# A change to a kernel

A Trainium2 kernel in raw Bass. Each change is traced through the code before it is run; then its result is given, and at the end why.

## The inputs

From the reference program:

~~~python
D_MODEL = 1024
BATCH = 1
SEQ = 512
DEPTH = 2
N_MEM = 256
NORM_EPS = 1e-6
NEG_INF = -1e30
ATTN_BLOCK = 128
LRU_WIDTH = 1024
LRU_BLOCKS = 16
LRU_BLOCK_DIM = LRU_WIDTH // LRU_BLOCKS
CONV_WIDTH = 4
LRU_C = 8.0
LRU_A_MIN = 0.9
LRU_A_MAX = 0.999
DIL_GROUPS = ((128, 1), (512, 4), (2048, 16))
DIL_HEADS = 4
DIL_HEAD_DIM = 128
DIL_WIDTH = DIL_HEADS * DIL_HEAD_DIM
DIL_QKV = len(DIL_GROUPS) * DIL_WIDTH
MEM_HEADS = 4
MEM_HEAD_DIM = 64
MEM_WIDTH = MEM_HEADS * MEM_HEAD_DIM
NSA_HEADS = 16
NSA_KV_GROUPS = 2
NSA_HEADS_PER_GROUP = NSA_HEADS // NSA_KV_GROUPS
NSA_HEAD_DIM = 64
NSA_WIDTH = NSA_HEADS * NSA_HEAD_DIM
NSA_KV = NSA_KV_GROUPS * NSA_HEAD_DIM
CMP_BLOCK = 32
CMP_STRIDE = 16
SLC_BLOCK = 64
SLC_TOP_N = 8
WIN_SIZE = 512
PHI_HIDDEN = 256
SEL_FORCE = 1e6
N_EVEN = (DEPTH + 1) // 2
N_ODD = DEPTH // 2
HAWK_IN_SPLITS = (LRU_WIDTH, LRU_WIDTH, DIL_QKV, DIL_QKV, DIL_QKV, DIL_WIDTH, MEM_WIDTH, MEM_WIDTH)
HAWK_IN = sum(HAWK_IN_SPLITS)
MEM_LEN = 256
def setup_inputs(seed=0):
    out = dict(first_inputs(seed))
    for name, value in second_inputs(seed + 1).items():
        if name != "x":
            out[name + "_2"] = value
    return out
def setup_inputs(seed=0):
    import zlib
    import numpy as np
    out = dict(_drawn_inputs(seed))
    spreads = {}
    factors = {'hawk_norm': 5.693,
     'hawk_gate_a_b': 8.0,
     'hawk_gate_x_b': 8.0,
     'hawk_mem_norm': 8.0,
     'nsa_norm': 7.273,
     'nsa_pe_k': 8.0,
     'nsa_pe_v': 2.949,
     'nsa_mem_norm': 8.0,
     'mem_2': 3.609,
     'lambda_q1_2': 4.649,
     'lambda_k1_2': 4.924,
     'lambda_q2_2': 8.0,
     'lambda_k2_2': 6.804,
     'diff_subln_g_2': 38.924,
     'w_mem_kv_2': 3.529,
     'w_br_mem_2': 3.528,
     'router_bias_2': 6.895}
    for name, (base, spread) in spreads.items():
        noise = np.random.default_rng([zlib.crc32(name.encode()), seed]).standard_normal(out[name].shape)
        drawn = base * np.exp(spread * noise) if base else spread * noise
        out[name] = __import__('jax').numpy.asarray(drawn.astype(out[name].dtype))
    for name, factor in factors.items():
        out[name] = (out[name] * factor).astype(out[name].dtype)
    return out
~~~

## The kernel

This version passes the check below. Parts that the changes do not touch are left out, as marked.

~~~python
import itertools
from collections import namedtuple
from contextlib import ExitStack, contextmanager
import concourse.bass as bass
import numpy as np
from concourse import mybir
F32 = mybir.dt.float32
F32R = mybir.dt.float32r
I32 = mybir.dt.int32
ALU = mybir.AluOpType
ACT = mybir.ActivationFunctionType
AX_X = mybir.AxisListType.X
P = 128
BANK = 512
SEQ = 512
TT = SEQ // P
D = 1024
DK = D // P
N_MEM = 256
MT = N_MEM // P
# ... lines 21 to 26 left out
DIL_GROUPS, DIL_HEADS, DIL_HD = 3, 4, 128
# ... lines 28 to 30 left out
NSA_COLS = dict(q=0, kc=1024, vc=1152, ks=1280, vs=1408, kw=1536, vw=1664, gates=1792, z=1840, qm=2864, zm=3120)
NSA_HEADS, NSA_GROUPS, NSA_HD = 16, 2, 64
# ... lines 33 to 36 left out
IN2 = dict(q=0, k=1024, v=2048, cb=3072, cc=3584, cu=4096, qm=4608, gates=5120)
DA_HEADS, DA_V = 8, 128
MEM2_HEADS, MEM2_HD = 4, 128
CONV2 = 512
N_EXPERTS, N_EGROUPS, PER_GROUP, D_FF = 16, 4, 4, 512
# ... lines 42 to 50 left out
def bag(**values):
    return namedtuple("Names", list(values))(**values)
class Chip:
    late = None
    ps = ident = columns = w_slots = col = fetched = n_fetched = early = n_early = expert_fetched = router_loaded = mem_inv = None
# ... lines 56 to 59 left out
        base, _, n = name.partition("*")
# ... lines 61 to 80 left out
def flat(ap):
    return ap.rearrange("p a b -> p (a b)")
def one(t, index, parts=slice(0, P)):
    return t[parts, bass.ds(index, 1), :].rearrange("p a b -> p (a b)")
def pairs(eng, n, first=0):
# ... lines 86 to 94 left out
def as_r(ap):
    t = ap.tensor
    if t.name not in rounded_views:
        nc, offset = places[t.name]
        rounded_views[t.name] = nc.alloc_sbuf_tensor_at(f"{t.name}_r", list(t.shape), F32R, offset=offset)
    return bass.AP(rounded_views[t.name], ap.offset, ap.ap)
# ... lines 101 to 103 left out
    return bag(hi=sb(f"{name}_hi", [P, k, n]), lo=sb(f"{name}_lo", [P, k, n]))
def three_passes(pe, out, left, right, start, stop):
    pe.matmul(out, as_r(left[1]), as_r(right[0]), start=start, stop=False)
    pe.matmul(out, as_r(left[0]), as_r(right[1]), start=False, stop=False)
    return pe.matmul(out, as_r(left[0]), as_r(right[0]), start=False, stop=stop)
def idle_products(pe, m, n, bank=7):
    for _ in range(n):
# ... lines 111 to 115 left out
def weight_part(m, slot):
    w = m.w_slots[slot]
    return w[:, 0:4, :], w[:, 4:8, :]
def rows_of(w, k0, ks, col, n):
    return w[k0 * P:(k0 + ks) * P, col:col + n].rearrange("(k p) n -> p k n", p=P)
HEAD_SIGNALS = ("head_loaded*2", "head_rounded", "head_split")
def head_start(m, w, col, hi, lo, ks, product, second, y=(), free=None, at=(), spans=None):
    spans = spans or [(0, col, 512)]
    def loads(place, first, ks):
        return [(k // 2, place[:, k:min(k + 2, ks), to:to + n], rows_of(w, first + k, min(2, ks - k), c, n)) for k in (0, 2) for to, c, n in spans]
    return bag(hi=hi, lo=lo, ks=ks, product=product, y=y, free=free, at=at, loaded=16 * len(spans), loads=loads(lo, 0, ks),
               second=loads(weight_part(m, 1)[1], *second))
def load_head(sp, s, head):
    for i, dst, src in head.loads:
# ... lines 130 to 132 left out
def round_head(act, s, head, rows=None):
    for n, (raw, hi) in enumerate(head_rows(head)):
        if rows is None or n in rows:
            if n >= len(head.y):
                act.wait_ge(s.head_loaded[(n - len(head.y)) // 2], head.loaded)
            act.activation(as_r(hi), raw, ACT.Copy).then_inc(s.head_rounded, 1)
def split_head(dve, s, head, rows=None):
    for n, (raw, hi) in enumerate(head_rows(head)):
        if rows is None or n in rows:
            dve.wait_ge(s.head_rounded, n + 1)
            dve.tensor_tensor(as_r(raw), raw, as_r(hi).bitcast(F32), ALU.subtract).then_inc(s.head_split, 1)
# ... lines 144 to 146 left out
def start_second(sp, m, head):
    for i, dst, src in head.second:
        sp.dma_start(dst, src).then_inc(m.early[i], 16)
        m.n_early[i] += 16
# ... lines 151 to 155 left out
def column_products(m, hi, lo, x):
    def product(pe, k):
        for j in range(4):
            mm = three_passes(pe, m.ps[:, j * BANK:(j + 1) * BANK], (hi[:, k, j * P:(j + 1) * P], lo[:, k, j * P:(j + 1) * P]),
                              (x.hi[:, k, :], x.lo[:, k, :]), k == 0, False)
        return mm
    return product
def token_products(m, hi, lo, y, y_hi):
    def product(pe, k):
        for t in range(TT):
            toks = slice(t * P, (t + 1) * P)
            mm = three_passes(pe, m.ps[:, t * BANK:(t + 1) * BANK], (y_hi[k][:, toks], y[k][:, toks]), (hi[:, k, :], lo[:, k, :]), k == 0, False)
        return mm
# ... lines 169 to 176 left out
def projection(nc, m, xT, jobs, ahead=False, head=None, beside=None, angles=None, rider=None, leave=None, early=False):
    ps = m.ps
    Chunk = namedtuple("Chunk", "job c per tile low turn wn read")
    plan, tiles, lows, turns, weighted, read = [], 0, 0, 0, 0, 0
# ... lines 181 to 201 left out
    left = final if leave else None
# ... lines 203 to 206 left out
        cols = BANK if job["kind"] in "MG" else job.get("ntok", SEQ) if job["kind"] == "T" else job["width"]
        at = (first_bank(n) + j) * BANK
        return ps[:, at:at + cols]
    def products(pe, n, j, slot, ks=range(4)):
        job = plan[n].job
        x, (hi, lo) = job.get("x", xT), (head.hi, head.lo) if head and n == 0 and slot == 0 else weight_part(m, slot)
        bank = (first_bank(n) + j) * BANK
        kind, col, w, first_col, toks_of = job["kind"], j * P, job["width"], 0, [j]
# ... lines 215 to 217 left out
        for at, t in enumerate(toks_of if kind == "N" else [0]):
# ... lines 219 to 343 left out
                        job["product"](pe, bank_of(n, j), j).then_inc(s.tile_ready, 1)
# ... lines 345 to 406 left out
                    job["take"](act, bank_of(n, j), c, j).then_inc(s.tile_taken, 1)
# ... lines 408 to 423 left out
        return bag(product=lambda pe, j: products(pe, left, j, 1), take=lambda act, j: job["take"](act, bank_of(left, j), c, j),
                   at=leave)
def take_T(dst, func=ACT.Copy, first=0, per=4, scale=1.0):
    return lambda act, bank, c, j: act.activation(dst[:, per * c + (first + j), :], bank, func, scale=scale)
def take_N(dst, func=ACT.Copy, width=512):
# ... lines 429 to 444 left out
    return bag(g=sb("norm_gain", [P, D]), b=sb("norm_shift", [P, D]), scratch=sb("norm_rows", [P, TT, D]), dump=sb("norm_squares", [P, 2, D]),
               sums=sb("sums", [P, TT, 2]), opened=sb("opened", [P, 1]),
               **{n: sb(n, [P, TT]) for n in ("minus_mean", "squares", "var", "root", "inv")})
# ... lines 448 to 488 left out
def output_product(nc, m, yT, w, x, head, y_hi, rescale=1.0, rider=None, norm=None, rms=None):
# ... lines 490 to 497 left out
            sums, var, root, inv = (sb(n, [P, TT]) for n in ("sums", "var", "root", "inv"))
            opened = sb("opened", [P, 1])
        before = t_.scratch[:, TT - 1, :] if norm else None
# ... lines 501 to 553 left out
                def product(t, k):
                    toks = slice(t * P, (t + 1) * P)
                    bank = 4 * n + t
                    return three_passes(pe, m.ps[:, bank * BANK:(bank + 1) * BANK],
                                        (y_hi[k0 + k][:, toks], yT[k0 + k][:, toks]), (w_hi[:, k, :], w_lo[:, k, :]),
                                        k0 + k == 0, k0 + k == K - 1)
# ... lines 560 to 710 left out
    return bag(pieces=running(len(u["pieces"]) for u in units),
               chunks=running(len(u["chunks"]) for u in units),
               dve_copies=running(sum(c["by"] == "dve" for c in u["chunks"]) for u in units),
               act_copies=running(sum(c["by"] == "act" for c in u["chunks"]) for u in units),
               products=running(u.get("products") is not None for u in units),
               closed=running(u["closes"] for u in units),
               scaled=running(len(u["pieces"]) if u["scales"] else 0 for u in units),
               mixed=running(len(u["pieces"]) if u["mixes"] else 0 for u in units))
def piece(mms, at, n, col, stat=0, parts=1, ready=None):
    return bag(mms=mms, at=at, n=n, col=col, stat=stat, parts=parts, ready=ready)
def unit(kind, pieces, chunks, closes=True, scales=True, mixes=False, **more):
    return dict(more, kind=kind, pieces=pieces, chunks=chunks, closes=closes, scales=scales, mixes=mixes)
def column_attention(nc, m, units, n_sets, lag, n_buf, n_slots, mode, tables=None, finish_by="dve", minus_lam=None,
                     zero_rows=(), zeros=None, loads=(), idle=(), head=None, n_keys=2, cmp_scores=None, carry=None):
    ps = m.ps
# ... lines 726 to 728 left out
    room = [flat(w[:, :, :]) for w in m.w_slots]
    width = 1280
# ... lines 731 to 736 left out
        places_ = [room[b // 3][:, (b % 3) * width:(b % 3 + 1) * width] for b in range(min(6, n_buf + n_keys))]
        for _ in range(n_buf + n_keys - 6):
            places_.append(sb("more_scores", [P, width])[:, :])
        e_of, by_key = places_[:n_buf], places_[n_buf:]
        ntop, total, wt = (sb(x, [P, n_slots, 16 if quads else TT]) for x in ("minus_top", "total", "weight"))
        cmp_keys = sb("cmp_by_key", [P, 2, SEQ]) if quads else None
# ... lines 743 to 746 left out
        def e(k, p):
            return e_of[k % n_buf][:, p.col:p.col + p.n]
        def score_ap(p):
            return ps[:, p.at:p.at + p.n]
        def key_place(k, c):
            u = units[k]
            if u["kind"] == "cmp":
                return cmp_keys[:, u["quad"] % 2, :]
            return by_key[k % n_keys][:, c["dst"]:c["dst"] + c["n"]]
# ... lines 756 to 887 left out
                    link(dve.tensor_tensor(e(k, p), score_ap(p), u["table"], ALU.add))
# ... lines 889 to 895 left out
                        dve.tensor_tensor_reduce(e(k, p), score_ap(p), u["tables"][n], -1.0, 3.0e38, ALU.add, ALU.min,
                                                 nt[:, p.stat:p.stat + 1]).then_inc(s.scanned, 1)
# ... lines 898 to 936 left out
            def mix(k):
                if units[k]["mixes"]:
                    for n, p in enumerate(units[k]["pieces"]):
                        dve.wait_ge(s.scaled, cnt.scaled[k] + n + 1)
                        dve.scalar_tensor_tensor(out=e(k - 1, p), in0=e(k - 1, p), scalar=wt[:, (k - 1) % n_slots, p.stat:p.stat + 1],
                                                 in1=e(k, p), op0=ALU.mult, op1=ALU.add).then_inc(s.mixed, 1)
            def copy(k):
                for n, c in enumerate(units[k]["chunks"]):
                    if c["by"] == "dve":
                        dve.wait_ge(s.turned, cnt.chunks[k] + n + 1)
                        if keys_left(k):
                            dve.wait_ge(s.multiplied, keys_left(k))
                        dve.tensor_copy(key_place(k, c), ps[:, c["at"]:c["at"] + c["n"]]).then_inc(s.copied_dve, 1)
            def finish(k):
                if units[k].get("finish") and finish_by == "dve":
                    dve.wait_ge(s.multiplied, cnt.products[k + 1])
                    units[k]["finish"](dve, ps[:, units[k]["out"] * BANK:(units[k]["out"] + 1) * BANK]).then_inc(s.out_taken, 1)
# ... lines 954 to 990 left out
            def copy(k):
                for n, c in enumerate(units[k]["chunks"]):
                    if c["by"] == "act":
                        act.wait_ge(s.turned, cnt.chunks[k] + n + 1)
                        if keys_left(k):
                            act.wait_ge(s.multiplied, keys_left(k))
                        act.activation(key_place(k, c), ps[:, c["at"]:c["at"] + c["n"]], ACT.Copy).then_inc(s.copied_act, 1)
            def finish(k):
                if units[k].get("finish") and finish_by == "act":
                    act.wait_ge(s.multiplied, cnt.products[k + 1])
                    units[k]["finish"](act, ps[:, units[k]["out"] * BANK:(units[k]["out"] + 1) * BANK]).then_inc(s.out_taken, 1)
# ... lines 1002 to 1061 left out
CAUSAL_COL = (0, 128, 384, 768)
CAUSAL_KEYS = (0, 512, 1024, 896)
CAUSAL_ORDER = ((0, 2), (2, 2), (1, 3), (3, 4))
def causal_chunks(base, first="dve", second="dve", third="act"):
    def turns(j):
        return [(CAUSAL_COL[t] + j * P, base + CAUSAL_KEYS[j] + (t - j) * P) for t in range(j, TT)]
    return [dict(by=first, at=base, n=512, dst=0, turns=turns(0)),
            dict(by=second, at=base + 512, n=512, dst=512, turns=turns(1) + turns(3)),
            dict(by=third, at=base + 1024, n=256, dst=1024, turns=turns(2))]
def causal_pieces(m, score_mms):
    return [piece(score_mms(m.ps[:, CAUSAL_AT[t]:CAUSAL_AT[t] + (t + 1) * P], t), CAUSAL_AT[t], (t + 1) * P, CAUSAL_COL[t], t, 1, ready)
            for t, ready in CAUSAL_ORDER]
def causal_tables(row):
    return [row[:, SEQ - (t + 1) * P:SEQ] for t, _ in CAUSAL_ORDER]
def causal_products(keys, value_of):
    return [(value_of(j), keys[:, CAUSAL_KEYS[j]:CAUSAL_KEYS[j] + (TT - j) * P], j * P, (TT - j) * P) for j in range(TT)]
# ... lines 1078 to 1181 left out
        def product(pe, bank, j):
            c = 2 * p + j // 2
            return pe.matmul(bank, blocks[j % 2][:, c, :], xc[:, c, :], start=True, stop=True)
# ... lines 1185 to 1187 left out
        def take(act, bank, c, j):
            c = 2 * p + j // 2
            dst, bias = ((rate, gab), (gi, gxb))[j % 2]
            return act.activation(dst[:, 2 * (p % 2) + j // 2, :], bank, ACT.Sigmoid, bias=bias[:, c:c + 1])
# ... lines 1192 to 1408 left out
        def _(pool):
            for t in blank:
                pool.memset(t[:, :, :, :], 0.0)
# ... lines 1412 to 1436 left out
        def _(act):
            for k in range(2 * DK):
                act.wait_ge(s.turned, full(k))
                to, g = (xT, gain) if k < DK else (memT, mem_gain)
                act.activation(as_r(to.hi[:, k % DK, :]), place(k), ACT.Copy, scale=g[:, k % DK:k % DK + 1]).then_inc(s.taken, 1)
        @block.vector
        def _(dve):
            for k in range(2 * DK):
                dve.wait_ge(s.taken, full(k))
                to, g = (xT, gain) if k < DK else (memT, mem_gain)
                dve.scalar_tensor_tensor(out=as_r(to.lo[:, k % DK, :]), in0=place(k), scalar=g[:, k % DK:k % DK + 1],
                                         in1=as_r(to.hi[:, k % DK, :]).bitcast(F32), op0=ALU.mult, op1=ALU.subtract).then_inc(s.split, 1)
        @block.gpsimd
        def _(pool):
            for t in blank:
                pool.memset(t[:, :, :, :], 0.0)
# ... lines 1453 to 1478 left out
                def value(j, tile=tile):
                    return v[:, j, tile * P:(tile + 1) * P]
# ... lines 1481 to 1499 left out
    def take(act, bank):
        for g in range(NSA_GROUPS):
            for h in range(2):
                n = SEQ - shift * h
                ins = act.activation(dst[64 * h:64 * h + 64, g, 0:n], bank[64 * g:64 * g + 64, shift * h:SEQ], ACT.Copy)
        return ins
# ... lines 1506 to 1538 left out
            def turn(i):
                pe.wait_ge(s.sums_taken, i + 1)
                for h in range(2):
                    n = 2 * i + h
                    pe.transpose(m.ps[:, (4 + n) * BANK:(4 + n) * BANK + rows], sums[0:rows, i, h * P:(h + 1) * P],
                                 m.ident[0:rows, 0:rows]).then_inc(s.turned, 1)
# ... lines 1545 to 1568 left out
        def _(pool):
            pool.memset(tables.zeros[:, :], 0.0)
# ... lines 1571 to 1640 left out
    def take(act, bank, c, j):
        for n, dst in enumerate((vs, vw)):
            act.activation(dst[:, j, :, 64:128], bank[:, n * P:(n + 1) * P].rearrange("p (g d) -> p g d", g=NSA_GROUPS), ACT.Copy)
        return act.activation(gates[:, j, :], bank[:, 2 * P:2 * P + 3 * NSA_HEADS], ACT.Sigmoid)
# ... lines 1645 to 1703 left out
def nsa_attention(nc, m, a, qs, ks, kw, k_cmp, vs, vw, v_cmp, gates, yT, moe, tables, memory, head):
    causal, cmp_tab, zeros = tables
    with Tensors(nc) as sb:
# ... lines 1707 to 1709 left out
        for q in range(NSA_HEADS // 4):
# ... lines 1711 to 1718 left out
            for h0 in (4 * q, 4 * q + 2):
                for b, (k_, v_) in enumerate(((ks, vs), (kw, vw))):
                    def products(even_keys, odd_keys, cmp_keys, h0=h0, b=b, v_=v_, g=g, q=q):
# ... lines 1722 to 1725 left out
                    for h in (h0, h0 + 1):
                        unit_of[h, b] = len(units)
                        more = dict(products=products, paired=True, out=6 + (h // 2) % 2, first=b == 0,
                                    finish=(lambda dve, bank, n=h // 2: gated_by(yT)(dve, bank, n)) if b else None) if h > h0 else {}
                        units.append(unit(
                            "table", head=h, opens=b == 0, gate=gates[:, :, 3 * h + b + 1],
                            tables=causal_tables(rows[:, h % 4, :]),
# ... lines 1733 to 1742 left out
        tables = dict(n=NSA_HEADS, build=build, build_quad=build_quad, n_rows=4, free=lambda head, cnt: cnt.pieces[unit_of[head - 4, 1] + 1],
# ... lines 1744 to 1746 left out
def tables_rider(sb, m, a):
# ... lines 1748 to 1751 left out
    memT, minus_lam = m.late.memT, m.late.minus_lam
# ... lines 1753 to 1766 left out
    def sync_tables(sp, s):
        sp.dma_start(pos[:, :], a["positions_2"].partition_broadcast(P)).then_inc(s.tables_loaded, 16)
        sp.dma_start(freq[:, :], a["rope_freq"]).then_inc(s.tables_loaded, 16)
        for i, name in enumerate(("q1", "q2", "k1", "k2")):
            for layer in range(2):
                sp.dma_start(lam[:, i, layer, :], a[f"lambda_{name}_2"][layer:layer + 1, :].partition_broadcast(P)).then_inc(s.tables_loaded, 16)
# ... lines 1773 to 1791 left out
    def act(eng, s):
        for k in range(DK):
            eng.wait_ge(s.mem_turned, k + 1)
            eng.activation(as_r(memT.hi[:, k, :]), m.ps[:, bank_of(k):bank_of(k) + N_MEM], ACT.Copy).then_inc(s.mem_taken, 1)
        eng.wait_ge(s.dots_ready, 2)
        eng.activation(flat(ex[:, :, :]), flat(dots[:, :, :]), ACT.Exp).then_inc(s.dots_exped, 1)
# ... lines 1798 to 1802 left out
    def link(dve, s, ins):
        counts["step"] += 1
        ins.then_inc(s.table_step, 1)
        dve.wait_ge(s.table_step, counts["step"])
# ... lines 1807 to 1811 left out
    def angle(dst, quarter):
        def run(dve, s):
# ... lines 1814 to 1819 left out
            src = posf[:, :]
            for c in (c1, c2, c3):
                link(dve, s, dve.scalar_tensor_tensor(out=dst, in0=turns[:, :], scalar=-c, in1=src, op0=ALU.mult, op1=ALU.add))
                src = dst
# ... lines 1824 to 1828 left out
    def finish_lambdas(dve, s):
        dve.wait_ge(s.dots_exped, 1)
        link(dve, s, dve.tensor_tensor(dots[:, 0, :], ex[:, 1, :], ex[:, 0, :], ALU.subtract))
        for layer in range(2):
            init = 0.8 - 0.6 * float(np.exp(-0.3 * layer))
            dve.tensor_scalar(minus_lam[:, layer:layer + 1], dots[:, 0, layer:layer + 1], -init, None, ALU.add)
# ... lines 1835 to 1837 left out
                part(dve, s)
        return run
    return bag(names=("mem_loaded", "tables_loaded", "mem_turned", "mem_taken", "mem_split", "dots_ready", "dots_exped", "table_step",
                      "reduced"),
# ... lines 1842 to 1866 stand in the diff
    dve.tensor_tensor(z[:, :, 2:], cc[:, :, :], cu[:, :, :], ALU.mult).then_inc(step, 1)
    yield
    dve.wait_ge(step, 2)
    for j in range(3):
        if j:
            dve.wait_ge(step, 2 + K * j)
        for k in range(K):
# ... lines 1874 to 1877 left out
                ins = dve.scalar_tensor_tensor(out=yT[:, k, :], in0=z[:, k, j:j + SEQ], scalar=col, in1=yT[:, k, :],
                                               op0=ALU.mult, op1=ALU.add)
            ins.then_inc(step, 1)
        yield
# ... lines 1882 to 1888 stand in the diff
        pieces += [(q, True, 0, False), (q, True, 4, True)]
        K = branches[b].tiles
        pieces += [(q, False, k, k + 4 == K) for k in range(0, K, 4)]
    last_of = {(q, gate): r for r, (q, gate, k0, last) in enumerate(pieces) if last}
    with Tensors(nc) as sb, stage(nc, "weights_loaded*2", "early_rounded", "rounded", "y_split", "weights_split", "read", "gated",
                                  "multiplied", "added", "picker_ready", "squared", "summed", "norm_step", "rooted", "spread",
                                  "normed", "chooser_ready", "inv_rounded", "inv_split", *HEAD_SIGNALS) as (block, s):
        sig = sb("sig", [P, 4, SEQ])
        prod = sb("prod", [P, 2, SEQ])
        y_hi = [sb("branch_hi", [P, b.tiles, SEQ]) for b in branches]
# ... lines 1899 to 1908 left out
        def _(sp):
            for r, (q, gate, k0, last) in enumerate(pieces):
# ... lines 1911 to 1918 left out
                if gate:
                    src = rows_of(w_gates, k0, 4, branches[b].gate * D + n * 512, 512)
                else:
                    src = rows_of(branches[b].w, k0, 4, n * 512, 512)
                sp.dma_start(weight_part(m, r % 2)[1], src).then_inc(
# ... lines 1924 to 1928 left out
        def _(pe):
            def norm_sums():
# ... lines 1931 to 1936 left out
            def norm_spread(heads, q):
                pe.wait_ge(s.inv_split, 1)
                pe.wait_ge(s.chooser_ready, 2)
                pe.wait_ge(s.multiplied, 4 * q)
                for part in (inv, inv_hi):
                    for h in heads:
                        rows, bank = slice(32 * (h % 4), 32 * (h % 4) + 32), (4 + h % 4) * BANK
                        mm = pe.matmul(m.ps[:, bank:bank + BANK], as_r(chooser[rows, h, :]), as_r(part[rows, :]), start=part is inv, stop=part is inv_hi)
                        if part is inv_hi:
                            mm.then_inc(s.spread, 1)
            for r, (q, gate, k0, last) in enumerate(pieces):
# ... lines 1948 to 1960 stand in the diff
                pe.wait_ge(s.weights_split, r)
                if gate:
                    right_hi, right_lo = xT.hi, xT.lo
# ... lines 1964 to 1970 stand in the diff
                        pe.wait_ge(s.gated if gate else s.multiplied, 4 * (q - 1) + j + 1)
                    bank = (j if gate else 4 + j) * BANK
                    for k in range(4):
# ... lines 1974 to 1977 left out
            begin_head(pe, s, next_head)
        @block.gpsimd
        def _(pool):
            pool.memset(picker[:, :, :], 0.0).then_inc(s.picker_ready, 1)
            pool.wait_ge(s.picker_ready, 1)
            pool.memset(flat(picker[:, :, :])[:, 0:64:33], 1.0).then_inc(s.picker_ready, 1)
        @block.scalar
        def _(act):
# ... lines 1986 to 1999 stand in the diff
                for j in range(4):
                    act.wait_ge(s.read, 4 * last_of[q, True] + j + 1)
                    if q:
                        act.wait_ge(s.multiplied, 4 * (q - 1) + j + 1)
                    act.activation(sig[:, j, :], m.ps[:, j * BANK:(j + 1) * BANK], ACT.Sigmoid).then_inc(s.gated, 1)
            act.wait_ge(s.added, 8)
            round_head(act, s, next_head)
        @block.vector
        def _(dve):
            counts = [0, 0]
            def invert():
                dve.wait_ge(s.summed, DA_HEADS)
                dve.tensor_scalar(var, m.ps[:, 4 * BANK:5 * BANK], 1.0 / P, LN_EPS, ALU.mult, ALU.add).then_inc(s.norm_step, 1)
                dve.wait_ge(s.rooted, 1)
                dve.reciprocal(inv[:, :], root).then_inc(s.norm_step, 1)
                dve.wait_ge(s.norm_step, 2)
                refine_rsqrt(dve, s.norm_step, 2, var, inv[:, :], root)
                dve.tensor_scalar(inv[:, :], inv[:, :], norm.factor, None, ALU.mult).then_inc(s.norm_step, 1)
                dve.wait_ge(s.norm_step, 6)
                split(dve, inv_hi[:, :], inv[:, :], s.inv_rounded, 1, s.inv_split)
            def scale_heads(heads):
# ... lines 2021 to 2025 left out
                dve.wait_ge(s.normed, heads[-1] + 1)
# ... lines 2027 to 2032 left out
            def split_weights(r):
                dve.wait_ge(s.weights_loaded[r % 2], 16 * ((r + 1) // 2))
# ... lines 2035 to 2040 left out
            def merge(q):
                n, b = steps[q]
                for j in range(4):
# ... lines 2044 to 2046 left out
                    to = prod[:, j % 2, :] if b else dst
                    dve.tensor_tensor(to, sig[:, j, :], m.ps[:, (4 + j) * BANK:(5 + j) * BANK], ALU.mult).then_inc(s.multiplied, 1)
                    if b:
                        dve.wait_ge(s.multiplied, 4 * q + j + 1)
# ... lines 2051 to 2054 left out
            merge_after = {min(last_of[q, False] + 1, len(pieces) - 1): q for q in range(len(steps) - 1)}
            for r, (q, gate, k0, last) in enumerate(pieces):
                if r == 0:
                    continue
# ... lines 2059 to 2067 stand in the diff
                        scale_heads(range(4))
                if r in merge_after:
                    merge(merge_after[r])
                    if merge_after[r] == 1:
                        scale_heads(range(4, DA_HEADS))
            split_head(dve, s, next_head)
# ... lines 2074 to 2077 left out
def round_piece(act, hi, raw, done):
    act.activation(as_r(flat(hi)), flat(raw), ACT.Copy).then_inc(done, 1)
def split_piece(dve, hi, raw, done):
    dve.tensor_tensor(as_r(flat(raw)), flat(raw), as_r(flat(hi)).bitcast(F32), ALU.subtract).then_inc(done, 1)
def route(block, s, sb, m, c, x, moe, hi, raw, fetched, first_rows, xe, picked_bank, turn_first, tail):
# ... lines 2083 to 2086 left out
    gm, gsel, hit, first, second, inside = (sb(n, [P, TT, 4]) for n in (
# ... lines 2088 to 2091 left out
    picked, place, earlier = (sb(n, [P, TT, N_EXPERTS]) for n in ("picked", "place", "earlier"))
# ... lines 2093 to 2104 left out
    def _(pe):
# ... lines 2106 to 2113 left out
        pe.matmul(count_bank, ones[:, :], flat(picked[:, :, :]), start=True, stop=True).then_inc(s.ranked, 1)
# ... lines 2115 to 2125 left out
    def _(act):
        act.activation(lgT[:, :], logit_bank, ACT.Copy).then_inc(s.logits_out, 1)
        act.wait_ge(s.centred, 1)
        act.activation(flat(sc[:, :, :]), flat(lg[:, :, :]), ACT.Exp).then_inc(s.exped, 1)
# ... lines 2130 to 2132 left out
        for half in range(2):
            act.wait_ge(s.rows_picked, half + 1)
            act.activation(xe[:, half * 512:(half + 1) * 512], m.ps[:, (picked_bank + half) * BANK:(picked_bank + half + 1) * BANK],
                           ACT.Copy).then_inc(s.rows_taken, 1)
    @block.gpsimd
    def _(pool):
        pool.wait_ge(s.placed, 1)
        for t in range(TT):
            for i in range(2):
                pool.indirect_dma_start(out=moe.x_rows, out_offset=bass.IndirectOffsetOnAxis(ap=moe.slot[:, i * TT + t:i * TT + t + 1], axis=0),
                                        in_=x[:, t, :], in_offset=None).then_inc(s.copied, 16)
# ... lines 2144 to 2238 left out
GATE, UP, DOWN = (0, 1), (2, 3), (4, 5)
KEPT = N_EXPERTS - 2
# ... lines 2241 to 2653 left out
def combine_and_norm(nc, m, x, kept, norm, xT, pieces, out):
    with Tensors(nc) as sb, stage(nc, "spread", "shift_loaded", "shift_rounded", "shift_split", "turned", "taken", "stored", "scaled", *NORM_SIGNALS) as (block, s):
# ... lines 2656 to 2685 left out
            def turn(t):
                pe.wait_ge(s.scaled, t + 1)
                for k in range(DK):
                    mm = pe.matmul(region(DK * t + k), x[:, t, k * P:(k + 1) * P], m.ident[:, :], start=False, stop=k % 4 == 3)
                    if k % 4 == 3:
                        mm.then_inc(s.turned, 1)
# ... lines 2692 to 2707 left out
        def _(act):
            def scale(t):
# ... lines 2710 to 2723 left out
        def _(dve):
            def add(t):
                dve.wait_ge(s.spread, t + 1)
                for half in range(2):
                    cols = slice(512 * half, 512 * half + 512)
# ... lines 2729 to 2732 left out
            if xT:
                dve.tensor_copy(as_r(picks[:, :, :]), m.ident[0:DK, 0:DK].unsqueeze(2).broadcast_to([DK, DK, P])).then_inc(s.shift_split, 1)
# ... lines 2735 to 2750 left out
def second_layer(nc, m, a, x, xT, layer, moe, last, out, head):
    w = a["w_in_2"][layer]
    init = 0.8 - 0.6 * float(np.exp(-0.3 * layer))
# ... lines 2754 to 2756 left out
    with Tensors(nc) as sb:
        ybT = [sb("attn_T", [P, 8, SEQ]), sb("conv_T", [P, 4, SEQ]), sb("mem_T", [P, 4, SEQ])]
        mergedT = sb("merged_T", [P, DK, SEQ])
# ... lines 2760 to 2780 left out
        with Tensors(nc) as sb1:
# ... lines 2782 to 2784 left out
            mask = sb1("mask", [P, SEQ])
            with Tensors(nc) as sb2:
                turned = sb2("turned", [P, 4, SEQ])
                carry = projection(nc, m, xT, [
                    dict(job("q", 2, 512, "T", take_T(q.lo)), turn=bag(raw=q.lo, hi=q.hi, scale=0.125)),
                    dict(job("k", 2, 512, "T", take_T(k.lo)), turn=bag(raw=k.lo, hi=k.hi, scale=1.0)),
                    job("v", 2, 512, "N", take_N(v)),
# ... lines 2792 to 2801 stand in the diff
        next_head = head_start(m, a["w_out_2"][layer], 0, hi, lo, 4, token_products(m, hi, lo, y, y_hi), (4, 4),
                               y=[(y[k], y_hi[k]) for k in range(4)])
        merge_branches(nc, m, xT, w[:, IN2["gates"]:], [
# ... lines 2805 to 2811 stand in the diff
            ybT[2][:, :, :], ybT[1][:, :, :], m.w_slots[0][:, 0:4, :], m.w_slots[0][:, 4:8, :]]
        with Tensors(nc) as sb0:
            more_hi = sb0("y_hi", [P, DK - 4, SEQ])
            y_hi += [more_hi[:, k, :] for k in range(DK - 4)]
            output_product(nc, m, y, a["w_out_2"][layer], x, next_head, y_hi, ALPHA, norm=bag(
                before=a["ln2_b_2"][layer - 1:layer, :] if layer else None, gain=a["ln1_g_2"][layer:layer + 1, :], shift=a["ln1_b_2"][layer:layer + 1, :],
                router=router, columns=mergedT,
# ... lines 2819 to 2831 left out
        def _(pe):
            for t in range(TT):
                turn_rows(pe, s, m, x, t, waits=False)
            pe.wait_ge(s.split, 2 * TT)
            head.product(pe, 0)
        @block.scalar
        def _(act):
            for t in range(TT):
                high_columns(act, s, m, xT, t)
        @block.vector
        def _(dve):
            for t in range(TT):
                low_columns(dve, s, m, xT, t, s.split)
# ... lines 2845 to 2872 left out
def program(nc, a, out):
    with Tensors(nc) as sb, nc.psum_tensor("ps", [P, 8 * BANK], F32) as ps:
# ... lines 2875 to 2911 left out
~~~

## The check

Each version is built for the chip and then run in the instruction-level simulator with its race detector on. The run must end, and the outputs must be finite and agree with the reference within bounds. A version can fail by a data race, a semaphore race, a deadlock, NaN or inf, wrong values, a read of memory that it has not written, or a refusal by the build. The simulator fills memory that was never written with NaN and refuses most reads of bytes that still belong to an earlier tile.

## Change 1, to the kernel above

~~~diff
--- before.py
+++ after.py
@@ -1842,25 +1842,201 @@
                sync=sync, sync_tables=sync_tables, act=act, pe={0: turn(range(4)), 1: turn(range(4, DK)), 2: banks_free},
                dve={1: mem_low(range(4)), 2: mem_low(range(4, DK)), 3: both(lambdas, angle(sin, 0.0)),
                     4: both(angle(cos, 0.25), finish_lambdas)})
-def diff_attention(nc, m, a, q, k, v, minus_lam, mask, head, carry):
-    def score_mms(h, c):
-        rows = slice(64 * c, 64 * c + 64)
-        def mms(out, t):
-            toks, keys = slice(t * P, (t + 1) * P), slice(0, (t + 1) * P)
-            return [(out, [(as_r(q.lo[rows, h, toks]), as_r(k.hi[rows, h, keys])),
-                           (as_r(q.hi[rows, h, toks]), as_r(k.lo[rows, h, keys])),
-                           (as_r(q.hi[rows, h, toks]), as_r(k.hi[rows, h, keys]))])]
-        return mms
-    units = []
-    for h in range(DA_HEADS):
-        def value(j, h=h):
-            return v[:, j, h * P:(h + 1) * P]
-        units.append(unit("table", causal_pieces(m, score_mms(h, 0)), [], closes=False, scales=False, tables=causal_tables(mask)))
-        units.append(unit("table", causal_pieces(m, score_mms(h, 1)), causal_chunks(1536, "act", "act", "act"), mixes=True,
-                          tables=causal_tables(mask), products=lambda keys, cmp_keys, value=value: causal_products(keys, value),
-                          out=6 + h % 2, first=True,
-                          finish=lambda dve, bank, h=h: dve.tensor_copy(q.hi[:, h, :], bank)))
-    column_attention(nc, m, units, 1, 3, 5, 4, "difference", minus_lam=minus_lam, head=head, carry=carry)
+DIFF_PAIRS = (((0, 3, 0), (1, 3, 1536)), ((0, 2, 512), (1, 1, 1280)), ((0, 0, 896), (1, 2, 2048)), ((0, 1, 1024), (1, 0, 2432)))
+DIFF_SCANS = ((0, 3, 0), (1, 3, 1536), (0, 2, 512), (1, 1, 1280), (0, 0, 896), (0, 1, 1024), (1, 2, 2048), (1, 0, 2432))
+DIFF_KEYS = ((0, (0,), 5, 512), (512, (1, 3), 6, 512), (1024, (2,), 5, 256))
+def diff_attention(nc, m, q, k, v, minus_lam, mask, head, carry):
+    ps, room, width = m.ps, [flat(w[:, :, :]) for w in m.w_slots], 1280
+    by_dve = (1, 3, 7)
+    with Tensors(nc) as sb, stage(nc, "scored", "scanned", "exped", "weighed", "scaled", "mixed", "turned", "copied", "multiplied", "out_taken",
+                                  "step", "carried", "carry_taken", *HEAD_SIGNALS) as (block, s):
+        places_ = [room[n // 3][:, n % 3 * width:(n % 3 + 1) * width] for n in range(6)]
+        first, second, keys = places_[0:2] + [places_[5]], (places_[2], sb("more_scores", [P, width])[:, :]), (places_[4], places_[3])
+        ntop, total, wt = (sb(n, [P, 2, 2, TT]) for n in ("minus_top", "total", "weight"))
+        def e(c, h, t):
+            place = second[h % 2] if c else first[h % 3]
+            return place[:, CAUSAL_COL[t]:CAUSAL_COL[t] + (t + 1) * P]
+        def key_place(h, n):
+            to, tiles, bank, cols = DIFF_KEYS[n]
+            return keys[h % 2][:, to:to + cols], ps[:, bank * BANK:bank * BANK + cols]
+        def out_bank():
+            return ps[:, 7 * BANK:8 * BANK]
+        @block.sync
+        def _(sp):
+            for (i, dst, src), heads in zip(head.loads, (2, 4)):
+                sp.wait_ge(s.scored, 8 * heads)
+                sp.dma_start(dst, src).then_inc(s.head_loaded[i], 16)
+            sp.wait_ge(s.multiplied, DA_HEADS - 1)
+            start_second(sp, m, head)
+        @block.tensor
+        def _(pe):
+            def scores(h, pair):
+                for n in range(3):
+                    for c, t, at in DIFF_PAIRS[pair]:
+                        rows, toks, cols = slice(64 * c, 64 * c + 64), slice(t * P, (t + 1) * P), slice(0, (t + 1) * P)
+                        left, right = ((q.lo, k.hi), (q.hi, k.lo), (q.hi, k.hi))[n]
+                        mm = pe.matmul(ps[:, at:at + (t + 1) * P], as_r(left[rows, h, toks]), as_r(right[rows, h, cols]), start=n == 0, stop=n == 2)
+                        if n == 2:
+                            mm.then_inc(s.scored, 1)
+            def all_scores(h):
+                for pair, scanned in enumerate((2, 6, 8, 8)):
+                    pe.wait_ge(s.scanned, 8 * (h - 1) + scanned)
+                    scores(h, pair)
+            def carried(j):
+                carry.product(pe, j).then_inc(s.carried, 1)
+            def turn(h, n):
+                pe.wait_ge(s.mixed, TT * (h + 1))
+                if n == 2:
+                    pe.wait_ge(s.copied, 3 * h + 1)
+                elif h:
+                    pe.wait_ge(s.copied, 3 * h)
+                to, tiles, bank, cols = DIFF_KEYS[n]
+                for j in tiles:
+                    for t in range(j, TT):
+                        at, col = bank * BANK + CAUSAL_KEYS[j] - to + (t - j) * P, CAUSAL_COL[t] + j * P
+                        mm = pe.transpose(ps[:, at:at + P], first[h % 3][:, col:col + P], m.ident[:, :])
+                mm.then_inc(s.turned, 1)
+            def product(h):
+                if h:
+                    pe.wait_ge(s.out_taken, h)
+                for n, (to, tiles, bank, cols) in enumerate(DIFF_KEYS):
+                    pe.wait_ge(s.copied, 3 * h + n + 1)
+                    for j in tiles:
+                        at, width = CAUSAL_KEYS[j], (TT - j) * P
+                        mm = pe.matmul(ps[:, 7 * BANK + j * P:8 * BANK], v[:, j, h * P:(h + 1) * P], keys[h % 2][:, at:at + width], start=j == 0, stop=j == 2)
+                mm.then_inc(s.multiplied, 1)
+            def head_row(n):
+                pe.wait_ge(s.head_split, n + 1)
+                head.product(pe, n)
+            scores(0, 0)
+            scores(0, 1)
+            carried(0)
+            pe.wait_ge(s.scanned, 4)
+            pe.wait_ge(s.carry_taken, 1)
+            scores(0, 2)
+            scores(0, 3)
+            carried(1)
+            all_scores(1)
+            carried(2)
+            carried(3)
+            for h in range(2, DA_HEADS):
+                all_scores(h)
+                if h == 2:
+                    pe.wait_ge(s.carry_taken, TT)
+                turn(h - 2, 0)
+                turn(h - 2, 1)
+                if h >= 3:
+                    product(h - 3)
+                turn(h - 2, 2)
+            pe.wait_ge(s.scanned, 8 * DA_HEADS)
+            head_row(0)
+            turn(6, 0)
+            turn(6, 1)
+            product(5)
+            turn(6, 2)
+            product(6)
+            turn(7, 0)
+            turn(7, 1)
+            head_row(1)
+            turn(7, 2)
+            product(7)
+            head_row(2)
+        @block.vector
+        def _(dve):
+            def scan(h, which):
+                for n in which:
+                    c, t, at = DIFF_SCANS[n]
+                    dve.wait_ge(s.scored, 8 * h + (2 if n < 2 else 4 if h == 0 and n < 4 else 8))
+                    dve.tensor_tensor_reduce(e(c, h, t), ps[:, at:at + (t + 1) * P], mask[:, SEQ - (t + 1) * P:SEQ], -1.0, 3.0e38, ALU.add, ALU.min,
+                                             ntop[:, h % 2, c, t:t + 1]).then_inc(s.scanned, 1)
+            def weigh(h):
+                dve.wait_ge(s.exped, 8 * (h + 1))
+                dve.reciprocal(wt[:, h % 2, :, :], total[:, h % 2, :, :]).then_inc(s.step, 1)
+                dve.wait_ge(s.step, h + 1)
+                dve.tensor_scalar(wt[:, h % 2, 1, :], wt[:, h % 2, 1, :], minus_lam[:, 0:1], None, ALU.mult).then_inc(s.weighed, 1)
+            def mix(h):
+                dve.wait_ge(s.weighed, h + 1)
+                for n, t in enumerate((3, 2, 1, 0)):
+                    dve.wait_ge(s.scaled, TT * h + n + 1)
+                    dve.scalar_tensor_tensor(out=e(0, h, t), in0=e(0, h, t), scalar=wt[:, h % 2, 0, t:t + 1], in1=e(1, h, t),
+                                             op0=ALU.mult, op1=ALU.add).then_inc(s.mixed, 1)
+            def finish(h):
+                if h in by_dve:
+                    dve.wait_ge(s.multiplied, h + 1)
+                    dve.tensor_copy(q.hi[:, h, :], out_bank()).then_inc(s.out_taken, 1)
+            for h in range(DA_HEADS):
+                if h >= 3:
+                    dve.wait_ge(s.turned, 3 * (h - 2))
+                if h >= 2:
+                    dve.wait_ge(s.carried, TT)
+                    dve.wait_ge(s.mixed, TT * (h - 1))
+                scan(h, (0, 1))
+                if h:
+                    weigh(h - 1)
+                scan(h, range(2, 8))
+                if h:
+                    mix(h - 1)
+                if h >= 3:
+                    finish(h - 3)
+            weigh(7)
+            mix(7)
+            finish(7)
+        @block.scalar
+        def _(act):
+            def exponent(h, which):
+                for n in which:
+                    c, t, at = DIFF_SCANS[n]
+                    act.wait_ge(s.scanned, 8 * h + n + 1)
+                    act.activation(e(c, h, t), e(c, h, t), ACT.Exp, bias=ntop[:, h % 2, c, t:t + 1], scale=-1.0,
+                                   accum_out=total[:, h % 2, c, t:t + 1]).then_inc(s.exped, 1)
+            def take(j):
+                act.wait_ge(s.carried, j + 1)
+                carry.take(act, j).then_inc(s.carry_taken, 1)
+            def copy(h, n):
+                act.wait_ge(s.turned, 3 * h + n + 1)
+                if h >= 2:
+                    act.wait_ge(s.multiplied, h - 1)
+                dst, src = key_place(h, n)
+                act.activation(dst, src, ACT.Copy).then_inc(s.copied, 1)
+            def finish(h):
+                if h not in by_dve:
+                    act.wait_ge(s.multiplied, h + 1)
+                    act.activation(q.hi[:, h, :], out_bank(), ACT.Copy).then_inc(s.out_taken, 1)
+            exponent(0, (0, 1, 2))
+            take(0)
+            exponent(0, range(3, 8))
+            take(1)
+            exponent(1, range(8))
+            take(2)
+            take(3)
+            for h in range(2, DA_HEADS):
+                exponent(h, (0, 1))
+                copy(h - 2, 0)
+                copy(h - 2, 1)
+                exponent(h, range(2, 8))
+                copy(h - 2, 2)
+                if h >= 3:
+                    finish(h - 3)
+                if h >= 5:
+                    act.wait_ge(s.scored, 8 * h)
+                    round_head(act, s, head, (h - 5,))
+            copy(6, 0)
+            copy(6, 1)
+            finish(5)
+            copy(6, 2)
+            act.wait_ge(s.scored, 8 * DA_HEADS)
+            round_head(act, s, head, (3,))
+            finish(6)
+            for n in range(3):
+                copy(7, n)
+        @block.gpsimd
+        def _(pool):
+            for h in range(DA_HEADS):
+                pool.wait_ge(s.weighed, h + 1)
+                for t in (3, 2, 1, 0):
+                    pool.tensor_scalar(e(1, h, t), e(1, h, t), wt[:, h % 2, 1, t:t + 1], 1.0, ALU.mult, ALU.mult).then_inc(s.scaled, 1)
+                if h >= 4:
+                    split_head(pool, s, head, (h - 4,))
 def gated_conv(dve, step, cb, cc, cu, z, weights, yT):
     K = CONV2 // P
     dve.memset(z[:, :, 0:2], 0.0).then_inc(step, 1)
@@ -1882,7 +2058,7 @@
     dve.wait_ge(step, 2 + 3 * K)
     dve.tensor_tensor(yT[:, :, :], yT[:, :, :], cb[:, :, :], ALU.mult)
     yield
-def merge_branches(nc, m, xT, w_gates, branches, norm, mergedT, head, next_head):
+def merge_branches(nc, m, xT, w_gates, branches, norm, mergedT, head, next_head, begun):
     steps = [(n, b) for n in range(2) for b in range(3)]
     pieces = []
     for q, (n, b) in enumerate(steps):
@@ -1948,13 +2124,12 @@
                 n, b = steps[q]
                 hi, lo = weight_part(m, r % 2) if r else (head.hi, head.lo)
                 if r == 0:
-                    for k in range(1, 4):
+                    for k in range(begun, 4):
                         for j in range(4):
                             mm = three_passes(pe, m.ps[:, j * BANK:(j + 1) * BANK], (hi[:, k, j * P:(j + 1) * P], lo[:, k, j * P:(j + 1) * P]),
                                               (xT.hi[:, k, :], xT.lo[:, k, :]), False, False)
                             if k == 3:
                                 mm.then_inc(s.read, 1)
-                    norm_sums()
                     continue
                 if not gate and q in (1, 2):
                     pe.wait_ge(s.normed, 4 * q)
@@ -1964,7 +2139,11 @@
                 else:
                     right_hi, right_lo = y_hi[b], branches[b].y
                     pe.wait_ge(s.y_split, y_base[b] + k0 + 4)
+                    if r == 2:
+                        pe.wait_ge(s.norm_step, 1)
                 for j in range(4):
+                    if r == 1 and j == 3:
+                        norm_sums()
                     if gate and (q, k0, j) in ((1, 4, 2), (2, 0, 2)):
                         norm_spread(range(4 * q - 4, 4 * q), q)
                     if k0 == 0 and q:
@@ -1986,14 +2165,14 @@
             def round_early(hi, lo):
                 for k in range(4):
                     act.activation(as_r(hi[:, k, :]), lo[:, k, :], ACT.Copy).then_inc(s.early_rounded, 1)
+            act.wait_ge(s.weights_loaded[1], 16)
+            round_early(*weight_part(m, 1))
+            round_early(y_hi[0], branches[0].y)
             for h in range(DA_HEADS):
                 act.activation(sq[:, h, :], norm.y[:, h, :], ACT.Square).then_inc(s.squared, 1)
-            act.wait_ge(s.weights_loaded[1], 16)
-            round_early(*weight_part(m, 1))
             for half in range(2):
                 act.activation(as_r(chooser[:, 4 * half:4 * half + 4, :]), m.ident[:, half:P:32].unsqueeze(2).broadcast_to([P, 4, P]),
                                ACT.Copy).then_inc(s.chooser_ready, 1)
-            round_early(y_hi[0], branches[0].y)
             act.wait_ge(s.norm_step, 1)
             act.activation(root, var, ACT.Sqrt).then_inc(s.rooted, 1)
             for q in range(len(steps)):
@@ -2059,9 +2238,10 @@
                 if r == 1:
                     low_early(0, *weight_part(m, 1), None)
                     low_early(4, y_hi[0], branches[0].y, s.y_split)
-                    invert()
                 else:
                     split_weights(r)
+                    if r == 2:
+                        invert()
                 if q in (1, 2) and gate and k0 == 4:
                     split_branch(q)
                     if q == 1:
@@ -2792,10 +2972,10 @@
                 ], head=head, angles=bag(cos=m.late.angles[:, 0, :], sin=m.late.angles[:, 1, :], turned=turned),
                         rider=bag(names=("mask_loaded",), dve={}, act={}, act_first=None, pool=None,
                                   sync=lambda sp, s: sp.dma_start(mask[:, :], a["mask_causal"]).then_inc(s.mask_loaded, 16),
-                                  landed=lambda sp, s: sp.wait_ge(s.mask_loaded, 16)), leave={0: (0,), 1: (1,), 2: (2, 3)})
+                                  landed=lambda sp, s: sp.wait_ge(s.mask_loaded, 16)), leave=True)
             hi, lo = mergedT[:, 4:8, :], mergedT[:, 0:4, :]
-            head = head_start(m, w, IN2["gates"] + D, hi, lo, 4, column_products(m, hi, lo, xT), (4, 4), free=7, at=(10, 12, 14, 16))
-            diff_attention(nc, m, a, q, k, v, m.late.minus_lam[:, layer:layer + 1], mask, head, carry)
+            head = head_start(m, w, IN2["gates"] + D, hi, lo, 4, column_products(m, hi, lo, xT), (4, 4))
+            diff_attention(nc, m, q, k, v, m.late.minus_lam[:, layer:layer + 1], mask, head, carry)
         y = [mergedT[:, k, :] for k in range(DK)]
         y_hi = [ybT[1][:, k, :] for k in range(4)]
         hi, lo = xT.hi[:, 0:4, :], xT.lo[:, 0:4, :]
@@ -2805,7 +2985,7 @@
             bag(gate=1, y=ybT[1], w=a["w_br_conv_2"][layer], tiles=4),
             bag(gate=2, y=ybT[2], w=a["w_br_mem_2"][layer], tiles=4),
             bag(gate=0, y=ybT[0], w=a["w_br_attn_2"][layer], tiles=8),
-        ], bag(y=ybT[0], gain=m.col["diff_subln_g_2"][:, layer:layer + 1], factor=1.0 - init), mergedT, head, next_head)
+        ], bag(y=ybT[0], gain=m.col["diff_subln_g_2"][:, layer:layer + 1], factor=1.0 - init), mergedT, head, next_head, 3)
         router = bag(w=sb("w_router", [P, DK, N_EXPERTS]), bias=sb("router_bias", [P, N_EXPERTS]), before=sb("before", [P, P]),
                      number=sb("block_number", [P, 1 + P]), own=sb("own_block", [P, 2, N_EXPERTS]), loaded=96 * (layer + 1))
         raw = [room[:, 4 * half:4 * half + 4, :] for room in (xT.hi, xT.lo, ybT[0]) for half in range(2)] + [
~~~

### Trace

1. The diff in order.
 - Old `diff_attention` (units through `column_attention`) becomes a hand-written stage. It uses banks 0-4 for scores, 5-6 for turns, 7 for output; `first` (3 places), `second` (2), `keys` (2); thirteen named semaphores plus the head signals.
 - `merge_branches` takes `begun`, and its r = 0 loop starts at `begun`.
 - `norm_sums()` moves to r = 1, j = 3, and r = 2 gains a wait on `norm_step`.
 - ScalarE does `round_early` twice before the squares.
 - `invert()` moves after `split_weights(2)`.
 - The calls change: `leave=True`, `head_start` without `free`/`at`, `begun` = 3.

2. Score layout. (0,3) is 0-511, bank 0. (0,2) is 512-895 and (0,0) 896-1023, bank 1. (0,1) is 1024-1279 and (1,1) 1280-1535, bank 2. (1,3) is bank 3. (1,2) is 2048-2431 and (1,0) 2432-2559, bank 4. Nothing overlaps or crosses a bank. The two interleaved groups of a pair lie in banks 0/3, 1/2, 1/4, 2/4, so no `start` clears an open group's bits. The Trainium skill's PSUM page says two row tiles must not write one bank together. Bank 2 takes rows 64-127 in pair 1 and rows 0-63 in pair 3. Pair 2 stands between with its own rows-64 products, and matmuls start and complete in program order, so the two do not meet.

3. Scans against the next scores. Completions arrive as (0,3),(1,3),(0,2),(1,1),(0,0),(1,2),(0,1),(1,0). For h = 0, scans 0-1 wait 2, scans 2-3 wait 4, the rest wait 8. Pair 2 of h = 0 waits `scanned` 4, so bank 1 has been read. For h = 1, pair 0 waits 2, when banks 0 and 3 are read. Pair 1 waits 6, covering (0,2),(1,1),(0,0),(0,1), every reader of banks 1-2. Pairs 2-3 wait 8. While pairs 1-3 are written, VectorE reads only banks 0 and 3, since later scans wait 8h+8. No collision there.

4. Score buffers. Does `scan(h)` overwrite live data? `first[h % 3]` last held h-3; `dve.wait_ge(s.turned, 3 * (h - 2))` is all three turns of it (h = 3: 3; h = 7: 15). `second[h % 2]` last held h-2; `s.mixed` at 4(h-1) covers its mix. `first[2]` and both `keys` are in slot 1, which carried products read; h = 2 waits `s.carried` 4 first, and keys are copied only after turns that follow `carried(3)`. `ntop`, `total` and `wt` have two slots: `exped` 8(h+1) closes the first, the `step` wait the second, the `mixed` wait the third (weigh(7) reuses slot 1 of h = 5; `mixed` ≥ 24 was met at h = 7).

5. Turns and products. `turn(h,0)` fills bank 5, 4×128. `turn(h,1)` fills bank 6 at 0-383 and 384-511. `turn(h,2)` fills bank 5 at 0-255 after `copied` 3h+1, which is the copy out of bank 5. The next head waits 3h. Keys alternate, and `copy` waits `multiplied` h-1, the product of h-2. Bank 7: j = 0 starts all 512 columns, then j = 1, 3, 2 add to suffixes. `out_taken` has two incrementing engines, but product h waits `out_taken` h and finish h waits `multiplied` h+1, so the increments form a chain. Each head is finished once: 1, 3, 7 by VectorE, 0, 2, 4, 5, 6 by ScalarE.

6. The carried tiles. `first_bank` is left out. The wait for `carry_taken` 1 before bank 4 and for all four before bank 5 fits banks 4-7; the printed lines do not prove it. How `leave=True` is used also lies partly in left-out lines; the printed uses are a truth test and `at=leave`.

7. Head rows. `lo` is mergedT rows 0-3, loaded after heads 2 and 4 are scored; rounds write rows 4-7 after heads 4, 5, 6, 7 are scored (`8 * h`, rows h-5). That pattern suits an operand living in mergedT by head. Loads have two entries and `head.loaded` is 16. Rows 0-2 go to banks 0-3 after `scanned` 64, with `head_split` 1, 2, 3. Row 3 is split by GpSimd at the end and multiplied in the next stage, which matches `begun` = 3. `start_second` fills slot 1 columns 2048-4095 after `multiplied` 7; head 7 uses `places_[3]`, columns 0-1279, and heads 5-6 have finished with the rest.

8. Does a cycle exist? GpSimd at h = 4 scales head 4, then waits `head_rounded` 1, given by ScalarE at the end of its h = 5. That needs scans of 5, turns of 3 and `multiplied` 3. None needs scaling of head 5. VectorE's mix(5) waits for scaling 5, which follows. For h = 7, mix(7) needs row 2 rounded, after exponent(7), copy(5) and finish(4), all free of mix(7). Tail: turn(6,2) needs copy(6,0); product(6) needs finish(5) and copy(6,2); row 3 is rounded after that; product(7) needs finish(6). ScalarE issues these in exactly that order, so it drains.

9. Operands. GpSimd touches SBUF only: `e(1,...)`, `wt`, mergedT rows. PSUM reads are on VectorE and ScalarE. `mix` computes e0·w0 + e1·(w1·minus_lam) over all four tiles, as `mixes` did before.

10. The merge stage. `norm_sums` now precedes the bank-3 group of r = 1. Its bank is read by `invert` as bank 4, which r = 2 would overwrite; `pe.wait_ge(s.norm_step, 1)` stands before that, and `norm_step` 1 comes from the only reader. Could `split_weights(2)` wait for ScalarE, which is held at `norm_step` 1? ScalarE's printed loop after the square root contains only sigmoids, no weight rounding, and the split's PE consumer is r = 2. PE reaches `norm_sums` in r = 1 without r = 2, so VectorE's `summed` wait is met. `early_rounded` keeps its order, weights then branch. merge(0) is after r = 3, past invert.

11. Space. `more_scores` is one 5 KiB place, as the old seven places needed; statistics are 64 bytes each. No growth worth a sum.

12. Weighing. No fault follows from the printed lines. The riskiest new access is the reuse of `first[h % 3]` by the scan, closed by `dve.wait_ge(s.turned, 3 * (h - 2))`. Left-out carry banks and the float32r split on GpSimd are the remaining doubt. The forecast is a pass.

Verdict before the run: it passes the check (chance of passing: 77 in 100).

### Result

The version failed with a data race.

~~~text
PsumBankConflict: PSUM bank conflict (core 0): PE WRITE(ps) and the earlier PE WRITE(ps) both use PSUM bank 2, partitions 0-31, and nothing orders them: the earlier instruction is PE instruction #5404 and engine PE is only synchronized with PE instructions through #5380. PSUM collision: two Tensor Engine matmuls from different row tiles (stationary operands at SBUF partitions 64 and 0, tiling mode 64x128) write the same PSUM bank quadrant (partitions 0-127 and 0-127) without ordering. The PE array runs different row tiles of one tiling mode concurrently; on trn2 this is NRT error 1004 (PSUM_COLLISION) at 4 or more fp32 columns per matmul and silently wrong sums at 1-2 columns.
Prior Instruction I-11271 :  PE Matmult out=[dt.float32@ps_set+1280:[[4096, 128], [1, 256]]] in=[dt.float32r@k_hi_125_r_10359_set+262656:[[4096, 64], [1, 256]], dt.float32r@attn_T_110_r_10269_set+262784:[[4096, 64], [1, 128]]] start_tensor_calc=False stop_tensor_calc=True tile_size=(64, 128) tile_position=(64, 0)  update:S[scored_15_0]++1
Current Instruction I-11280 :  PE Matmult wait:S[scanned_15_0]>=8 out=[dt.float32@ps_set+1024:[[4096, 128], [1, 256]]] in=[dt.float32r@k_hi_125_r_10359_set+512:[[4096, 64], [1, 256]], dt.float32r@merged_T_113_r_10268_set+640:[[4096, 64], [1, 128]]] start_tensor_calc=True stop_tensor_calc=False tile_size=(64, 128) tile_position=(0, 0) 
~~~

## Trying a fix

The message sets the last product of (1,1), head 1 (columns 1280-1535, SBUF partitions 64-127), against the first product of (0,1), head 1 (columns 1024-1279, partitions 0-63). Both use bank 2 from different row tiles. Step 2 noticed the pair, but took program order for enough; row tiles run concurrently. `all_scores(1)` waits `scanned` 8 before pair 3, which covers head 0 only; head 0 itself is safe through `scanned` 4. The fault comes from `DIFF_PAIRS` together with `for pair, scanned in enumerate((2, 6, 8, 8)):`. The repair must order (1,1) before (0,1). Scans cannot: (1,1) is scanned after `scored` 8h+8. Regrouping cannot: each c needs 768 columns outside banks 0 and 3. So TensorE waits `scored` 8h+4. Banks 1 and 4 each keep one row tile.

~~~diff
--- before.py
+++ after.py
@@ -1882,4 +1882,6 @@
                 for pair, scanned in enumerate((2, 6, 8, 8)):
                     pe.wait_ge(s.scanned, 8 * (h - 1) + scanned)
+                    if pair == 3:
+                        pe.wait_ge(s.scored, 8 * h + 4)
                     scores(h, pair)
             def carried(j):
~~~

The fourth `scored` increment of each head sits on the last product of (1,1), so the wait orders it before (0,1). In the other direction `scanned` 6 already covers the old (0,1). The count is reached by earlier TensorE work alone, so no cycle arises. Pair 2's later increments follow the counted ones on the same engine. Remaining risk: a second fault in the carried banks, the GpSimd split or the reordered merge stage. Chance of passing: 80 in 100.

The patched version passed the check.

The pass confirms that the wait closes the reported conflict, and no second fault showed; the version was not run on a chip. The patch cures the fault: the fourth `scored` increment of a head is the completion of (1,1) itself. Pair 2 stays free of the wait. Given up is only the queueing of pair 3 ahead of that completion in heads 1 to 7. The try's "Scans cannot" holds only while the scan waits stay as written. Head 0 is ordered by a scan: its scans 2-3 wait for `scored` 4, and `pe.wait_ge(s.scanned, 4)` stands before its pair 2. Doing the same in later heads would need changes on both engines and was not run.

## Why change 1 failed

The Trainium skill's PSUM page leaves it to software to keep row tiles out of one bank at the same time. Before the change each unit scored a single c; the waits that kept successive units apart likely stand in left-out lines. Chip harm is unclear: pair 2's six matmuls stand between, three of them on rows 64-127, and whether the two writes can still overlap is not settled.

The trace in hindsight. Step 2 found the pair and then closed it with "matmuls start and complete in program order, so the two do not meet". Start and completion order do not exclude overlap: the skill's tensor-engine page describes row tiles running concurrently. A semaphore was needed and none was sought.

Step 3 listed the waits of `all_scores` but used them only for VectorE's reads of the previous head. Its remark that VectorE reads only banks 0 and 3 while pairs 1-3 are written is too strong: pair 1 of a later head waits for only six scans of the head before, so that head's scans 6-7, both of bank 4, may still run. Pair 1 writes banks 1 and 2, so no fault follows. The reason given, 8h+8, leaves out head 0's scans 2-3, which the step itself had put at `scored` 4; `pe.wait_ge(s.scanned, 4)` guards them there.

Step 7 is off by one where it loads `lo` after heads 2 and 4 are scored: `sp.wait_ge(s.scored, 8 * heads)` with 2 and 4 waits for two and four heads, the last of them heads 1 and 3. That slip hides no fault either. Step 12 then ranked the reuse of `first[h % 3]` as riskiest, passing over bank 2. Its "No fault follows from the printed lines" is false: the printed waits of `all_scores` leave the two writes to bank 2 unordered.

To carry over. When a change lets matmuls from different row tiles of one tiling mode write the same PSUM bank and partitions, look for a semaphore wait or an explicit drain between them that implies the earlier write has completed; the wait may be on that write's own increment, on that of a later matmul, or on that of a reader which waited for it. Program order on the Tensor engine does not satisfy this check.
